# A change to a kernel

A Trainium2 kernel in Tile. Each change is traced through the code before it is run; then its result is given, and at the end why.

## The inputs

From the reference program:

~~~python
D_MODEL = 1024
BATCH = 1
SEQ = 1024
DEPTH = 1
DEC_BATCH = 8
DEC_SEQ = 4
PAST_LEN = 4096
PAGE_SIZE = 128
N_HEADS_A = 8
N_KV_A = 2
HD_A = 64
GROUP_A = N_HEADS_A // N_KV_A
WINDOW = 128
BLOCK = WINDOW
ROPE_THETA = 500000.0
ROPE_DIM = HD_A // 4
N_HEADS_R = 4
DK_R = 128
DV_R = 256
RET_CHUNK = 128
RET_THETA = 10000.0
D_FF = 3 * D_MODEL
CONV_W = 3
EPS = 1e-6
NEG_INF = -1e30
Q_A = N_HEADS_A * HD_A
KV_A = N_KV_A * HD_A
QK_R = N_HEADS_R * DK_R
V_R = N_HEADS_R * DV_R
D_IN = Q_A + 2 * KV_A + 2 * QK_R + 2 * V_R + 2 * D_MODEL
kernel_name = 'hybrid_swa_sink_retention_convffn_step'
_drawn_inputs = setup_inputs
def setup_inputs(seed: int = 0) -> dict:
    key = jax.random.key(seed)
    ks = jax.random.split(key, 20)
    F2 = 2 * D_FF
    def nrm(k, shape, scale):
        return jax.random.normal(k, shape, jnp.float32) * scale
    return {
        'x_prompt': nrm(ks[0], (BATCH, SEQ, D_MODEL), 1.0),
        'x_sample': nrm(ks[1], (DEC_BATCH, DEC_SEQ, D_MODEL), 1.0),
        'cache_k': nrm(ks[2], (DEPTH, DEC_BATCH, WINDOW, N_KV_A, HD_A), 1.0),
        'cache_v': nrm(ks[3], (DEPTH, DEC_BATCH, WINDOW, N_KV_A, HD_A), 1.0),
        'state_ret': nrm(ks[4], (DEPTH, DEC_BATCH, N_HEADS_R, DK_R, DV_R), 0.3),
        'state_conv': nrm(ks[5], (DEPTH, DEC_BATCH, CONV_W - 1, F2), 1.0),
        'w_in': nrm(ks[6], (DEPTH, D_MODEL, D_IN), D_MODEL ** -0.5),
        'attn_sinks': nrm(ks[7], (DEPTH, N_HEADS_A), 0.5),
        'w_a_proj': nrm(ks[8], (DEPTH, Q_A, D_MODEL), Q_A ** -0.5),
        'w_r_proj': nrm(ks[9], (DEPTH, V_R, D_MODEL), V_R ** -0.5),
        'w_o': nrm(ks[10], (DEPTH, D_MODEL, D_MODEL), D_MODEL ** -0.5),
        'g_pre_mix': 1.0 + nrm(ks[11], (DEPTH, D_MODEL), 0.05),
        'g_post_mix': 1.0 + nrm(ks[12], (DEPTH, D_MODEL), 0.05),
        'g_pre_ffn': 1.0 + nrm(ks[13], (DEPTH, D_MODEL), 0.05),
        'g_post_ffn': 1.0 + nrm(ks[14], (DEPTH, D_MODEL), 0.05),
        'w_up': nrm(ks[15], (DEPTH, D_MODEL, F2), D_MODEL ** -0.5),
        'conv_w': nrm(ks[16], (DEPTH, CONV_W, F2), CONV_W ** -0.5),
        'conv_b': nrm(ks[17], (DEPTH, F2), 0.01),
        'w_down': nrm(ks[18], (DEPTH, D_FF, D_MODEL), D_FF ** -0.5),
    }
def setup_inputs(seed=0):
    import zlib
    import numpy as np
    out = dict(_drawn_inputs(seed))
    spreads = {}
    factors = {'attn_sinks': 22.64, 'conv_b': 6.899}
    for name, (base, spread) in spreads.items():
        noise = np.random.default_rng([zlib.crc32(name.encode()), seed]).standard_normal(out[name].shape)
        drawn = base * np.exp(spread * noise) if base else spread * noise
        out[name] = __import__('jax').numpy.asarray(drawn.astype(out[name].dtype))
    for name, factor in factors.items():
        out[name] = (out[name] * factor).astype(out[name].dtype)
    return out
~~~

## The kernel

This version passes the check below. Parts that the changes do not touch are left out, as marked.

~~~python
import itertools
import numpy as np
from contextlib import ExitStack
import concourse.bass as bass
import concourse.tile as tile
from concourse import mybir
from concourse.masks import make_identity
F32 = mybir.dt.float32
F32R = mybir.dt.float32r
U32 = mybir.dt.uint32
AF = mybir.ActivationFunctionType
ALU = mybir.AluOpType
AX = mybir.AxisListType
PSUM = bass.MemoryType.PSUM
DRAM = bass.MemoryType.DRAM
P = 128
D = 1024
KD = D // P
SEQ = 1024
NB = 8
DB, DS = 8, 4
NS = DB * DS
T = NS + SEQ
SMP = 8
CHUNKS = [(0, 288), (288, 384), (672, 384)]
CTILES = [(8, 0, 1), (2, 3, 4), (5, 6, 7)]
LCHUNKS = [(0, 416), (416, 384), (800, 256)]
LTILES = [(8, 0, 1, 2), (3, 4, 5), (6, 7)]
PAST = 4096
DFF = 3072
F2 = 2 * DFF
NPAIR = DFF // P
SLICE = 4
EPS = 1e-6
NEG = -1e30
Q0, K0, V0, QR0, KR0, VR0, GR0, GA0, GM0 = (
    0, 512, 640, 768, 1280, 1792, 2816, 3840, 4864)
GAMMA = [1.0 - 2.0 ** (-5 - h) for h in range(4)]
DK_SCALE = 128.0 ** -0.5
def rows(tt):
    return NS if tt == SMP else P
def cols(tt):
    return slice(0, NS) if tt == SMP else slice(NS + P * tt, NS + P * tt + P)
def constants():
    f = np.float32
    pos = np.concatenate([np.tile(PAST + np.arange(DS), DB), np.arange(SEQ)]).astype(f)
# ... lines 47 to 55 left out
    rcos, rsin = np.cos(th).astype(f), np.sin(th).astype(f)
# ... lines 57 to 88 left out
A_SHUF = [i + 8 if i < 8 else (i - 8 if i < 16 else i) for i in range(32)]
R_SHUF = [i ^ 1 for i in range(32)]
NPRE = 3
N_T = 16
A11, A12, A22, S1, S2, S3, S4 = range(7)
PORD = (A11, A12, S2, S3, A22, S1, S4)
HW = T // 4
ROWS_A22 = [(0, NS), (NS, P), (NS + P, HW - NS - P), (2 * HW + 8, P), (2 * HW + 8 + P, P)]
ROWS_S4 = [(HW, P), (HW + P, P), (2 * HW - 8, 16)]
LASTP = [(0, 136, [(3 * HW, 8), (3 * HW + 8, P)]), (136, 128, [(3 * HW + 136, P)])]
NU = 6 * DB
UW = NU + 2 + SEQ
def trunk(ctx, tc, I, O):
    nc = tc.nc
    mult, add, sub = ALU.mult, ALU.add, ALU.subtract
    V, S, G, TE = nc.vector, nc.scalar, nc.gpsimd, nc.tensor
    ld, st = nc.sync, nc.gpsimd
    def pool(name, bufs=1, stack=None, side="right", **kw):
        if stack is not None:
            kw.update(side=side, reuse_waits="tile")
        return (stack or ctx).enter_context(tc.tile_pool(name=name, bufs=bufs, **kw))
# ... lines 110 to 113 left out
    gm_d = dram.tile([2 * KD, P, T], F32, name="gm_d")
    a_d = dram.tile([KD, P, T], F32, name="a_d")
    z_d = dram.tile([4, P, 7, 2, HW], F32, name="z_d")
    r_d = dram.tile([4, 1, P, KD, 2 * P], F32, name="r_d")
    new_d = dram.tile([2, NS, P], F32, name="new_d")
    qk_d = dram.tile([4, 2, P, T], F32, name="qk_d")
    gr_d = dram.tile([4, 2, P, T], F32, name="gr_d")
    v_d = dram.tile([4, NB + 1, P, 256], F32, name="v_d")
    x2_d = dram.tile([NB + 1, P, D], F32, name="x2_d")
    h_d = dram.tile([NPAIR, P, T], F32, name="h_d")
    t_d = dram.tile([NPAIR // 2, P, 4, 2, HW], F32, name="t_d")
    s_d = dram.tile([4, 3, P, KD, 2 * P], F32, name="s_d")
    cst = pool("cst")
    sml = pool("sml", 4)
    wraw = pool("wraw", 2)
    wsp = pool("wsp", 3)
    x_stack, t_stack, ps_stack, tr_stack, at_stack = (ExitStack() for _ in range(5))
    xpool = pool("xpool", stack=x_stack, side="left")
    tpool = pool("tpool", N_T, stack=t_stack, side="left")
    def ppool(name, bufs, stack):
        return pool(name, bufs, stack=stack, side="left", space=PSUM)
    def small_pools():
        return [ppool(n, b, ps_stack) for n, b in (("pmm", 2), ("pa", 3), ("pb", 2), ("pc1", 1))]
    pmm, pa, pb, pc1 = small_pools()
    def TT(name, shape=(P, T), dt=F32):
        return tpool.tile(list(shape), dt, name=name, tag="T")
    rt_stack, ph_stack, sm_stack = (ExitStack() for _ in range(3))
    rpool = pool("rpool", 3, stack=rt_stack)
    def RT(name):
        return rpool.tile([P, 384], F32, name=name, tag="rope")
    def pin(ins):
        tc.keep_in_program_order(ins)
    PIN = [False]
    def pinned(ins):
        if PIN[0]:
            pin(ins)
    def psum(pl, tag, dt=F32):
        return pl.tile([P, 512], dt, name="ps_" + tag, tag=tag)
    def ps_mm():
        return psum(pmm, "mm")
    def ps_a(dt=F32):
        return psum(pa, "a", dt)
    def ps_b(dt=F32):
        return psum(pb, "b", dt)
    def ps_c(dt=F32):
        return psum(pc1, "c", dt)
    def ps_8(j=0):
        return psum(p8, "mt"[j])
    def ps_t():
        return ps_8(1)
    ident = cst.tile([P, P], F32, name="ident")
    make_identity(nc, ident)
    mhalf = cst.tile([P, 16], F32, name="mhalf")
    G.memset(mhalf, -0.5)
    X = (xpool.tile([P, KD, T], F32R, name="xh"), xpool.tile([P, KD, T], F32R, name="xl"))
    def f32(ap):
        return ap.bitcast(F32)
    def ew(eng, out, in0, in1, op):
        if eng is V:
            pinned(V.scalar_tensor_tensor(out=out, in0=in0, scalar=1.0, in1=in1, op0=mult, op1=op))
        else:
            eng.tensor_tensor(out=out, in0=in0, in1=in1, op=op)
    def split(hi, lo, src, eng=None):
        pinned(S.copy(out=hi, in_=src))
        ew(eng or V, lo, src, f32(hi), sub)
    def weights(k, n, parts, where=None, eng=None, later=None):
        raw = wraw.tile([P, k, n], F32, name="w_raw", tag="raw")
        for dst, src in parts:
            ld.dma_start(out=dst(raw), in_=src)
        if where is not None:
            tag = {"tag": "T"} if where is tpool else {"bufs": 2}
            hi = where.tile([P, k, n], F32R, name="w_hiT", **tag)
            lo = where.tile([P, k, n], F32R, name="w_loT", **tag)
        else:
            hi = wsp.tile([P, k, n], F32R, name="w_hi", tag="hi")
            lo = wsp.tile([P, k, n], F32R, name="w_lo", tag="lo")
# ... lines 190 to 196 left out
    def wcols(w, c0, n, r0=0, k=KD, **kw):
        src = w[r0:r0 + k * P, c0:c0 + n].rearrange("(k p) n -> p k n", p=P)
        return weights(k, n, [(lambda r: r, src)], **kw)
    def mm3(ps, wh, wl, xh, xl, start, stop, **kw):
        TE.matmul(ps, wh, xh, start=start, stop=False, **kw)
        TE.matmul(ps, wh, xl, start=False, stop=False, **kw)
        TE.matmul(ps, wl, xh, start=False, stop=stop, **kw)
    def sample_cols(t):
        for i in range(2):
            G.tensor_copy(out=t[:, :, NS * i:NS * i + NS], in_=X[i][:, :, 0:NS])
    def actX(k, c0, n):
        return X[0][:, k, c0:c0 + n], X[1][:, k, c0:c0 + n]
    def gemm_chunk(w, act, c0, n, nk=KD, n0=0, ps=None):
        wh, wl = w
        ps = ps_mm() if ps is None else ps
        for k in range(nk):
            xh, xl = act(k, c0, n)
            mm3(ps[:, :n], wh[:, k, n0:n0 + P], wl[:, k, n0:n0 + P], xh, xl, k == 0, k == nk - 1)
        return ps[:, :n]
    def gemm(w, act, evac, nk=KD, n0=0):
        for ci, (c0, n) in enumerate(CHUNKS):
            evac(ci, c0, n, gemm_chunk(w, act, c0, n, nk, n0))
    def rsqrt_mean(ss, n, r, c, eps=EPS):
        ms = sml.tile([P, 16], F32, name="ms")
        pinned(V.tensor_scalar(out=ms[:r, :c], in0=ss, scalar1=1.0 / n, scalar2=eps, op0=mult, op1=add))
        rs = sml.tile([P, 16], F32, name="rs")
        G.tensor_tensor(out=rs[:r, :c], in0=ms[:r, :c], in1=mhalf[:r, :c], op=ALU.pow)
        return rs[:r, :c]
    def quad_sums(w, d, m, pt, kk, q, eng=None):
        eng = eng or V
        q = q[:, :, :2 * P]
        for u in range(2):
            r0, c0 = 1024 * pt + 512 * kk, (m + 4 * u) * P
            pin(ld.dma_start(out=q[:, :, u * P:u * P + P],
                             in_=w[r0:r0 + 512, c0:c0 + P].rearrange("(k p) n -> p k n", p=P)))
        a11, a12, a21, a22 = (q[:, r::2, u * P:u * P + P] for u in range(2) for r in range(2))
        ew(eng, a22, a21, a22, add)
        ew(V, a21, a11, a21, sub)
        ew(eng, a11, a22, a11, sub)
        ew(eng, a12, a12, a11, sub)
        st.dma_start(out=d[m, pt, :, 4 * kk:4 * kk + 4], in_=q)
    def down_sums(n, q, eng=None):
        quad_sums(w_down, s_d, n // 6, n // 2 % 3, n % 2, q, eng)
    def quad_weights(raw, w, d, p, c, pt):
# ... lines 241 to 249 left out
        hi = wsp.tile([P, KD, P], F32R, name="w_hi", tag="hi")
        lo = wsp.tile([P, KD, P], F32R, name="w_lo", tag="lo")
        split(hi, lo, raw)
        return hi, lo
    NSPL = [0]
    wx = {}
    def w_split(src, eng):
        NSPL[0] += 1
        if NSPL[0] % 7 == 0:
            t = wx["sum"].tile([P, 8, P], F32R, name="w7x")
        else:
            t = wsp.tile([P, 8, P], F32R, name="w7", tag=("hi", "lo")[NSPL[0] % 7 % 2])
        S.copy(out=t[:, 0:4], in_=src)
        ew(eng, t[:, 4:8], src, f32(t)[:, 0:4], sub)
        return t
    NRAW = [0]
    def pair_weights(w, c0, c1):
        r = []
        for c in (c0, c1):
            NRAW[0] += 1
            raw = (wx["raw"] if NRAW[0] % 3 == 0 else wraw).tile([P, KD, P], F32, name="w_raw", tag="raw")
            ld.dma_start(out=raw, in_=w[:, c:c + P].rearrange("(k p) n -> p k n", p=P))
            r.append(raw)
        return r[0][:, 0:4], r[0][:, 4:8], r[1][:, 0:4], r[1][:, 4:8]
    def pair_split(ws):
        a11, a12, a21, a22 = ws
        s1, s2 = [wx["sum"].tile([P, 4, P], F32, name="s%d" % q) for q in range(2)]
        yield w_split(a11, V)
        ew(V, s1, a21, a22, add)
        yield w_split(s1, V)
        ew(V, s2, s1, a11, sub)
        yield w_split(s2, V)
        yield w_split(a12, V)
        ew(V, a21, a11, a21, sub)
        yield w_split(a21, V)
        yield w_split(a22, V)
        ew(V, a12, a12, s2, sub)
        yield w_split(a12, V)
    def quad(j, r, half, a, b):
        c = (2 * j + half) * HW
        return [f32(x)[:, 4 * r:4 * r + 4, c + a:c + b] for x in X]
    def combos(j, a, b, tiles):
        b11, b12, b21, b22 = (quad(j, r, half, a, b) for r in range(2) for half in range(2))
        t2, t3, t = [x[:, :, a:b] for x in tiles]
        ew(V, t3, b22[0], b12[0], sub)
        ew(V, t, b22[1], b12[1], sub)
        ew(V, t3, t3, t, add)
        ew(V, t2, t3, b11[0], add)
        ew(V, t2, t2, b11[1], add)
        ew(V, t, b21[0], t2, sub)
        ew(V, t, t, b21[1], add)
    def t1(j, out, t2, eng):
        b22 = quad(j, 1, 1, 0, HW)
        ew(eng, out, b22[0], t2, sub)
        ew(eng, out, out, b22[1], add)
    def b12_X(j):
        c = (2 * j + 1) * HW
        return X[0][:, 0:4, c:c + HW], X[1][:, 0:4, c:c + HW]
    def xop(ex, p, j, k):
        if (p, j) in ex:
            return ex[p, j][0][:, k], ex[p, j][1][:, k]
        r, half = {A11: (0, 0), A12: (1, 0), S1: (0, 1), S4: (1, 1)}[p]
        c = (2 * j + half) * HW
        return X[0][:, 4 * r + k, c:c + HW], X[1][:, 4 * r + k, c:c + HW]
    def seven(ws, ex, bank, dst, evict, after=None, prime=False):
# ... lines 315 to 366 left out
    def load_x(dst, tt):
        return ld.dma_start(out=dst, in_=xs_in if tt == SMP else xp[tt * P:(tt + 1) * P, :])
    def to_X(src, tt, psf, qs=None):
        n, c = rows(tt), cols(tt)
        per = min(KD, 512 // n)
        for q in range(KD // per) if qs is None else qs:
            ps = psf()
            for k in range(per):
                TE.transpose(ps[:, k * n:(k + 1) * n],
                             src[:, (per * q + k) * P:(per * q + k + 1) * P], ident[:n, :n])
            v = ps[:, :per * n].rearrange("p (k t) -> p k t", k=per)
            split(X[0][:, per * q:per * q + per, c], X[1][:, per * q:per * q + per, c], v)
    def bcast(vec, name):
        t = TT(name, (P, D))
        ld.dma_start(out=t, in_=vec.partition_broadcast(P))
        return t
    def rope(ps, c0, n, mask, cosT, sinT, out):
        sh = RT("sh")
        V.stream_shuffle(sh[:, :n], ps, mask)
        t1 = RT("t1") if out is None else out
        V.tensor_tensor(out=t1[:, :n], in0=ps, in1=cosT[:, c0:c0 + n], op=mult)
        V.tensor_tensor(out=sh[:, :n], in0=sh[:, :n], in1=sinT[:, c0:c0 + n], op=mult)
        V.tensor_tensor(out=t1[:, :n], in0=t1[:, :n], in1=sh[:, :n], op=add)
        return t1[:, :n]
    def norm_load(tt):
        xt = (TT("xt", (P, D)) if tt in (SMP, 0, 1) else p0.tile([P, D], F32, name="xt", bufs=2))[:rows(tt)]
        pin(load_x(xt, tt))
        return xt
    def norm_square(xt):
        n = xt.shape[0]
        xn = p0.tile([P, D], F32, name="xn", bufs=3)[:n]
        ss = sml.tile([P, 1], F32, name="ss")[:n]
        pinned(S.activation(xn, xt, AF.Square, accum_out=ss))
        return xn, ss
    def norm_scale(xn, xt, r, g, n=slice(0, D)):
        pinned(V.scalar_tensor_tensor(out=xn[:, n], in0=xt[:, n], scalar=r, in1=g, op0=mult, op1=mult))
    def norm_in(tt, xt=None):
        n = rows(tt)
        xt = norm_load(tt) if xt is None else xt
        xn, ss = norm_square(xt)
        norm_scale(xn, xt, rsqrt_mean(ss, D, n, 1), g_pre[:n])
        PIN[0] = False
        to_X(xn, tt, ps_a)
    attp = pool("attp", 1, stack=at_stack)
    p0 = pool("p0", 1, stack=ph_stack)
    g_row = p0.tile([1, D], F32, name="g_row")
    one = p0.tile([1, P], F32, name="one")
# ... lines 414 to 417 left out
    g_pre = p0.tile([P, D], F32, name="g_pre")
# ... lines 419 to 422 left out
    kv8 = attp.tile([P, 2, 2, P], F32, name="kv8")
    kT8 = attp.tile([P, NS], F32, name="kT8")
    qs8 = attp.tile([P, 2, 4, NS], F32, name="qs8")
# ... lines 426 to 460 left out
    def q_weights(j, **kw):
        def src(c0):
            return w_in[:, c0:c0 + 64].rearrange("(k p) n -> p k n", p=P)
        return weights(KD, P, [(lambda r: r[:, :, 0:64], src(64 * j)),
                               (lambda r: r[:, :, 64:128], src(256 + 64 * j))], **kw)
    def ev_q(j):
        def ev(ci, c0, n, ps):
            t = rope(ps, c0, n, A_SHUF, acos, asin, None)
            for v in range(2):
                a, b = halves[v], halves[1 - v]
                q = qS[j][v]
                S.activation(q[a, c0:c0 + n], t[a], AF.Copy, scale=0.125)
                V.scalar_tensor_tensor(out=q[b, c0:c0 + n], in0=t[a], scalar=0.125,
                                       in1=f32(q[a, c0:c0 + n]), op0=mult, op1=sub)
                if ci == 0:
                    S.activation(qs8[a, v, j, :], t[a, 0:NS], AF.Copy, scale=0.125)
        return ev
    kS = [[TT("kS%d%d" % (s, v), dt=F32R) for v in range(2)] for s in range(2)]
    vS = [TT("vS%d" % v, (P, NB, P), F32R) for v in range(2)]
    qS = [[TT("qS%d%d" % (j, v), dt=F32R) for v in range(2)] for j in range(2)]
    vraw = TT("vraw", (P, NB, P))
    acos, asin = TT("acos"), TT("asin")
    wk, wv = [], []
    units = [(wcols(w_in, K0, P, later=wk), ev_k), (wcols(w_in, V0, P, later=wv), ev_v)]
# ... lines 485 to 491 left out
    def gain(hf):
        pin(S.copy(out=g_pre[:, hs[hf]], in_=gps[hf]))
# ... lines 494 to 514 left out
    for tt in CTILES[1]:
        norm_in(tt)
    units.append((q_weights(0, eng=G), ev_q(0)))
    units.append((q_weights(1, where=tpool, eng=G), ev_q(1)))
    for ci, (c0, n) in enumerate(CHUNKS):
        for tt in CTILES[2] if ci == 1 else ():
# ... lines 521 to 525 left out
    def AT(name, shape, dt=F32, **kw):
        return ap.tile(list(shape), dt, name=name, **kw)
# ... lines 528 to 533 left out
    V.tensor_tensor(out=dv, in0=vraw[:, 1:], in1=vraw[:, :NB - 1], op=sub)
# ... lines 535 to 546 left out
        G.tensor_copy(out=sinkc[32 * g:32 * g + 32, :], in_=sink[32 * g:32 * g + 32, g::4])
# ... lines 548 to 552 left out
    def attn_pair(jp, blk):
        c = cols(blk)
        comb = AT("comb", (P, 4, P + 1), bufs=2)
        G.tensor_copy(out=comb[:, :, P:].rearrange("p (v j) o -> p v (j o)", v=2),
                      in_=sink.rearrange("p (v a j) -> p a v j", v=2, a=2)[:, jp])
        for v in range(2):
# ... lines 559 to 566 left out
            S.copy(out=cj, in_=cur)
            V.copy_predicated(out=cj, mask=up, data=ps[:, :, :P] if blk else negt.broadcast_to([P, 2, P]))
        negm = sml.tile([P, 4], F32, name="negm")
        V.tensor_reduce(out=negm, in_=comb, axis=AX.X, op=ALU.max, negate=True)
        den = sml.tile([P, 4], F32, name="den")
# ... lines 572 to 574 left out
        V.reciprocal(out=den, in_=den)
# ... lines 576 to 582 left out
        if blk:
            pc = AT("pc", (P, 2, 4, P), F32R, bufs=2)
            for s in range(2):
                V.tensor_tensor(out=pc[:, s], in0=f32(ph[:, s]), in1=tri.broadcast_to([P, 4, P]), op=mult)
        po = ps_c().rearrange("p (v g q) -> p v g q", v=2, g=2)
        tmp = AT("pvt", (P, 2, P))
# ... lines 589 to 599 left out
    for j in range(2, 4):
        qS.append([TT("qS%d%d" % (j, v), dt=F32R) for v in range(2)])
    for blk in range(NB):
        attn_pair(0, blk)
# ... lines 604 to 606 left out
    for blk in range(NB):
        attn_pair(1, blk)
    smask, cvt, ckT = TT("smask"), TT("cvt", (P, DB, P)), TT("ckT", (P, DB * P))
    ld.dma_start(out=smask, in_=I["smask"])
    ld.dma_start(out=cvt, in_=I["cache_v"][0].rearrange("b r k d -> r b (k d)"))
# ... lines 612 to 615 left out
    for v in range(2):
        sc = TT("sc", (P, T + 1))
        lq = qs8[:, v].rearrange("p g t -> p (g t)")
        for c0, n, rhs in ((0, 512, ckT[:, 0:512]), (512, 512, ckT[:, 512:]), (SEQ, NS, kT8)):
# ... lines 620 to 622 left out
        G.tensor_copy(out=sc[:, T:], in_=sinkc[:, v:v + 1])
        negm = sml.tile([P, 1], F32, name="negm8")
        V.tensor_reduce(out=negm, in_=sc, axis=AX.X, op=ALU.max, negate=True)
        den = sml.tile([P, 4], F32, name="den")[:, :1]
        S.activation(sc, sc, AF.Exp, bias=negm, accum_out=den)
        V.reciprocal(out=den, in_=den)
        V.tensor_scalar(out=sc, in0=sc, scalar1=den, scalar2=None, op0=mult)
        pT = AT("pT", (P, DB, P), tag="pc", bufs=2)
        for q in range(2):
# ... lines 632 to 652 left out
    pq = ppool("pq", 1, ps_stack)
# ... lines 654 to 657 left out
    def quarters(t):
        return t.rearrange("p (k x) -> p k x", k=4)
    def actA(k, c0, n):
        return qS[k][0][:, c0:c0 + n], qS[k][1][:, c0:c0 + n]
    def attn_proj(mm):
        def src(r0):
            return w_a[r0:r0 + 256, 256 * mm:256 * mm + 256].rearrange("(g d) n -> d g n", d=64)
        w = weights(4, 256, [(lambda r: r[0:64], src(0)), (lambda r: r[64:128], src(256))])
        for half in range(2):
            y = p2.tile([P, T], F32, name="y_a", bufs=2)
            for c0, n in CHUNKS[1:] + CHUNKS[:1]:
                S.copy(out=y[:, c0:c0 + n], in_=gemm_chunk(w, actA, c0, n, 4, half * P, ps_a()))
            st.dma_start(out=gm_d[2 * mm + half], in_=y)
    ex1 = {}
    def x_sums(j):
        b12 = b12_X(j)
        t2, t3, t, u1 = tiles = [p2.tile([P, 4, HW], F32, name="ts%d" % q) for q in range(4)]
        combos(j, 0, HW, tiles[:3])
        t1(j, u1, t2, V)
        split(*b12, u1)
        for p, src in ((S2, t2), (S3, t3), (A22, t)):
            ex1[p, j] = [TT("ex", (P, 4, HW), F32R) for _ in range(2)]
            split(*ex1[p, j], src)
    for mm in range(4):
# ... lines 682 to 686 left out
    def ST(name, shape, dt=F32, **kw):
        return rp.tile(list(shape), dt, name=name, **kw)
    def of_half(d, j):
        return d.rearrange("i p t -> p i t")[:, :, 2 * HW * j:2 * HW * (j + 1)]
    def both(t):
        return t.rearrange("p (i c) -> p i c", i=2)
    def over(t, j):
        return t[:, 2 * HW * j:2 * HW * (j + 1)].rearrange("p (i c) -> p i c", i=1).broadcast_to([P, 2, 2 * HW])
    def post_qk(h):
        def post(j, o):
            sh = TT("sh")
            V.stream_shuffle(sh, o, R_SHUF)
            G.tensor_tensor(out=both(o), in0=both(o), in1=over(rcos, j), op=mult)
            V.tensor_tensor(out=both(sh), in0=both(sh), in1=over(rsin, j), op=mult)
            ew(G, o, o, sh, add)
            st.dma_start(out=of_half(qk_d[h], j), in_=both(o))
        return post
    def post_gate(h):
        def post(j, o):
            S.activation(o, o, AF.Silu)
            st.dma_start(out=of_half(gr_d[h], j), in_=both(o))
        return post
    def post_ga(m):
        def post(j, o):
            y = TT("ya")
            ld.dma_start(out=both(y), in_=of_half(gm_d[m:m + 2], j))
            S.activation(o, o, AF.Sigmoid)
            ew(V, o, o, y, mult)
            st.dma_start(out=of_half(a_d[m:m + 2], j), in_=both(o))
        return post
    def post_gm(m):
        def post(j, o):
            st.dma_start(out=of_half(gm_d[KD + m:KD + m + 2], j), in_=both(o))
        return post
    pairs = [(QR0 + P * h, KR0 + P * h, post_qk(h)) for h in range(4)]
    pairs += [(GR0 + 256 * h, GR0 + 256 * h + P, post_gate(h)) for h in range(4)]
    pairs += [(GA0 + m * P, GA0 + m * P + P, post_ga(m)) for m in range(0, KD, 2)]
    pairs += [(GM0 + m * P, GM0 + m * P + P, post_gm(m)) for m in range(0, KD, 2)]
    def in_ahead(n):
        ws = pair_split(pair_weights(w_in, *pairs[n][:2]))
        return itertools.chain([next(ws) for _ in range(NPRE)], ws)
    PW = [in_ahead(0)]
    def in_pair(n):
        ws, post, ops = PW[0], pairs[n][2], {}
        for j in range(2):
            o = TT("pair")
            c11, c12, c21, c22 = (o[:, HW * i:HW * i + HW] for i in range(4))
            bk = [psum(pq, "q%d" % b)[:, :HW] for b in range(3)]
            for p in (A11, S1, S2, A12, S3, A22, S4):
                t = ops[p] = next(ws) if j == 0 else ops[p]
                ps = bk[{A11: 0, A12: 0, S2: 1, S3: 1, A22: 1, S1: 2, S4: 2}[p]]
                if p == S2:
                    if n == j == 0:
                        TE.matmul(ps, t[:, 0], xop(ex1, p, j, 0)[0], start=True, stop=True)
                    S.copy(out=ps, in_=bk[0])
                for k in range(4):
                    xh, xl = xop(ex1, p, j, k)
                    mm3(ps, t[:, k], t[:, 4 + k], xh, xl, p in (A11, S1) and k == 0, k == 3,
                        skip_group_check=p not in (A11, S1))
                if p in (A12, S1, S2, A22):
                    S.copy(out={A12: c11, S1: c22, S2: c12, A22: c21}[p], in_=ps)
                elif p != A11:
                    c = c22 if p == S3 else c12
                    V.tensor_tensor(out=c, in0=ps, in1=c, op=add)
            if j == 1 and n + 1 < len(pairs):
                PW[0] = in_ahead(n + 1)
            post(j, o)
    rcos, rsin = ST("rcos", (P, T)), ST("rsin", (P, T))
    ld.dma_start(out=rcos, in_=I["rcos"])
    ld.dma_start(out=rsin, in_=I["rsin"])
    oeps = wx["sum"].tile([P, 2, 4], F32, name="oeps")
    kdec = wx["sum"].tile([P, 2, 4], F32, name="kdec")
    bm = ST("bm", (P, DB))
    for nm, t in (("oeps", oeps), ("kdec", kdec), ("bm", bm)):
        ld.dma_start(out=t, in_=I[nm])
    q8 = ST("q8", (P, 2 * NS * (DB + 1)), F32R)
    G.memset(f32(q8), 0.0)
    QD = 2 * NS + DS
    q8d = [q8[:, NS * i:NS * i + QD * DB].rearrange("p (b x) -> p b x", x=QD)[:, :, 0:DS]
           for i in range(2)]
    z8 = wx["sum"].tile([P, 4, 2, NS], F32, name="z8")
    def rep(a):
        return a.rearrange("p (o t) -> p o t", o=1).broadcast_to([P, 4, NS])
    def finish(po, n, s, h):
        ssq = sml.tile([P, 1], F32, name="ss")[:n]
        o = ST("o", (P, 256), bufs=2)[:n]
        S.activation(o, po[:n, :256], AF.Square, accum_out=ssq)
        r = rsqrt_mean(ssq, 256, n, 1, oeps[:n, s, h:h + 1])
        S.mul(o, po[:n, :256], r)
        return o
    def turn(ps, o):
        n = o.shape[0]
        for e in range(2):
            TE.transpose(ps[:, 256 + e * P:256 + e * P + n], o[:, e * P:(e + 1) * P], ident[:n, :n])
        return ps[:, 256:512].rearrange("p (e t) -> p e t", e=2)[:, :, :n]
    def sample(h):
        gS = float(GAMMA[h] ** 4)
        dm = ST("dm", (P, P), bufs=2)
        ld.dma_start(out=dm, in_=I["dmask"][:, h, 1])
        qk8 = ST("qk8", (P, 2, NS), bufs=2)
        ld.dma_start(out=qk8, in_=qk_d[h].rearrange("i p t -> p i t")[:, :, :NS])
        vs = ST("vs8", (P, 256), bufs=2)[:NS]
        ld.dma_start(out=vs, in_=v_d[h, SMP, :NS])
        r8 = ST("r8", (P, 2, P), bufs=2)
        for i in range(2):
            S.copy(out=r8[:, i, :].rearrange("p (o t) -> p o t", o=4), in_=rep(qk8[:, i]))
        v8 = ST("v8", (P, 256), F32R, bufs=2)
        S.copy(out=v8[0:32], in_=vs)
        S.copy(out=v8[64:96], in_=vs)
        V.tensor_tensor(out=v8[32:64], in0=vs, in1=f32(v8)[0:32], op=sub)
        V.tensor_tensor(out=v8[96:128], in0=vs, in1=f32(v8)[0:32], op=sub)
        ps = ps_a()
        TE.matmul(ps[:, :P], r8[:, 1, :], r8[:, 0, :], start=True, stop=True)
        TE.transpose(ps[:, P:2 * P], r8[:, 1, :], ident)
        t8 = ST("t8", (P, 2, P))
        V.tensor_tensor(out=t8[:, 0], in0=ps[:, :P], in1=dm, op=mult)
        S.mul(t8[:, 1], ps[:, P:2 * P], kdec[:, 1, h:h + 1])
        h8 = ST("h8", (P, 2, P), F32R)
        S.copy(out=h8[:, 0:2], in_=t8)
        V.tensor_tensor(out=h8[64:, 0:2], in0=t8[64:], in1=f32(h8)[64:, 0:2], op=sub)
        split(*q8d, qk8[:, 0].rearrange("p (b t) -> p b t", t=DS))
        pt = ps_b()
        po = pt[:2 * NS, :256]
        TE.matmul(po, h8[:, 0, 0:2 * NS], v8, start=True, stop=False)
        for bb in range(0, DB, 2):
            s0 = ST("s0", (P, 2, 256), bufs=2)
            ld.dma_start(out=s0, in_=I["state_ret"][0, bb:bb + 2, h].rearrange("b k e -> k b e"))
            s0s = ST("s0s", (P, 2, 2, 256), F32R)
            split(s0s[:, 0], s0s[:, 1], s0)
            for b in range(2):
                q = q8[:, 2 * NS * (bb + b):2 * NS * (bb + b + 1)]
                for s in range(2):
                    TE.matmul(po, q, s0s[:, s, b], start=False, stop=bb + b == DB - 1 and s == 1)
            pk = ps_a()
            for b in range(2):
                kb = ST("kb", (P, P), F32R, bufs=2)
                V.tensor_scalar(out=kb, in0=f32(h8)[:, 1], scalar1=bm[:, bb + b:bb + b + 1],
                                scalar2=None, op0=mult)
                TE.matmul(pk[:, 256 * b:256 * b + 256], kb, v8, start=True, stop=True)
            V.scalar_tensor_tensor(out=s0, in0=s0, scalar=gS,
                                   in1=pk.rearrange("p (b e) -> p b e", b=2), op0=mult, op1=add)
            st.dma_start(out=O["ret_sample"][0, bb:bb + 2, h].rearrange("b k e -> k b e"), in_=s0)
        os8 = ST("o", (P, 256), bufs=2)[:NS]
        S.copy(out=os8, in_=po[NS:2 * NS])
        V.tensor_tensor(out=os8, in0=po[0:NS], in1=os8, op=add)
        S.copy(out=z8[:, h], in_=turn(pt, finish(os8, NS, 1, h)))
    for h in range(4):
        in_pair(h)
        sample(h)
    in_pair(4)
    for nm in "kv":
        pin(st.dma_start(out=O[nm + "_sample"][0].rearrange("b r k d -> b r (k d)")[:, 0:P - DS, :],
                         in_=I["cache_" + nm][0].rearrange("b r k d -> b r (k d)")[:, DS:P, :]))
    ph_stack.close()
    rp = pool("rp", 1, stack=ph_stack)
    def halves_of(t):
        return t.rearrange("p (j x c) -> p j x c", j=2, x=2)
    def z_sums(h, z, j):
        b11, b12, b21, b22 = (z[:, HW * i:HW * i + HW] for i in range(4))
        t1, t2, t3, t4 = (q[:, i] for q in (ST("zt", (P, 4, HW), bufs=2),) for i in range(4))
        ew(V, t1, b12, b11, sub)
        ew(V, t3, b22, b12, sub)
        ew(V, t2, b22, t1, sub)
        ew(V, t4, b21, t2, sub)
        for i, t in enumerate((t1, t2, t3, t4)):
            st.dma_start(out=z_d[h, :, 3 + i, j], in_=t)
        if h < 3:
            st.dma_start(out=z_d[h, :, 0, j], in_=b11)
            st.dma_start(out=z_d[h, :, 1, j], in_=b21)
        st.dma_start(out=z_d[h, :, 2, j], in_=b22)
    zlast = []
    def head(h):
        gL = float(GAMMA[h] ** 128)
        dm = ST("dm", (P, P))
        ld.dma_start(out=dm, in_=I["dmask"][:, h, 0])
        gt = []
        for j in range(2):
            gt.append(TT("z"))
            ld.dma_start(out=both(gt[j]), in_=of_half(gr_d[h], j))
        g = both(gt[0])[:, :, 0:NS]
        V.tensor_tensor(out=g, in0=g, in1=z8[:, h], op=mult)
        if h == 3:
            zlast.extend(gt)
        state = sts = qk2 = None
        for tt in range(NB):
            if tt % 2 == 0:
                qk2 = ST("qk2", (P, 2, 2 * P), bufs=2)
                c = NS + P * tt
                ld.dma_start(out=qk2, in_=qk_d[h].rearrange("i p t -> p i t")[:, :, c:c + 2 * P])
            q, k = (qk2[:, i, P * (tt % 2):P * (tt % 2) + P] for i in range(2))
            raw = ST("v_raw", (P, 256), bufs=2)
            ld.dma_start(out=raw, in_=v_d[h, tt])
            vt = ST("vt", (P, 2, 256), F32R, bufs=2)
            vh, vl = vt[:, 0], vt[:, 1]
            split(vh, vl, raw)
            ps = ps_a()
            TE.matmul(ps[:, :P], k, q, start=True, stop=True)
            TE.transpose(ps[:, P:2 * P], k, ident)
            s32 = ST("s32", (P, P))
            V.tensor_tensor(out=s32, in0=ps[:, :P], in1=dm, op=mult)
            sT = ST("sT", (P, 2, P), F32R, bufs=2)
            split(sT[:, 0], sT[:, 1], s32)
            kt = ST("kt", (P, 2, P), F32R, bufs=2)
            S.mul(kt[:, 0], ps[:, P:2 * P], kdec[:, 0, h:h + 1])
            V.scalar_tensor_tensor(out=kt[:, 1], in0=ps[:, P:2 * P], scalar=kdec[:, 0, h:h + 1],
                                   in1=f32(kt)[:, 0], op0=mult, op1=sub)
            pt = ps_b()
            po = pt[:, :256]
            mm3(po, sT[:, 0], sT[:, 1], vh, vl, True, tt == 0)
            if tt:
                qs = ST("qs", (P, 2, P), F32R)
                split(qs[:, 0], qs[:, 1], q)
                mm3(po, qs[:, 0], qs[:, 1], sts[:, 0], sts[:, 1], False, True)
            pk = ps[:, 256:]
            mm3(pk, kt[:, 0], kt[:, 1], vh, vl, True, True)
            ns_ = ST("state", (P, 256), bufs=2)
            if tt:
                V.scalar_tensor_tensor(out=ns_, in0=state, scalar=gL, in1=pk, op0=mult, op1=add)
            else:
                V.tensor_copy(out=ns_, in_=pk)
            state = ns_
            if tt < NB - 1:
                sts = ST("sts", (P, 2, 256), F32R, bufs=2)
                split(sts[:, 0], sts[:, 1], state)
            else:
# ... lines 912 to 914 left out
            while a < NS + P * tt + P:
                j = a // (2 * HW)
                b = min(NS + P * tt + P, 2 * HW * (j + 1))
                g = both(gt[j])[:, :, a - 2 * HW * j:b - 2 * HW * j]
                V.tensor_tensor(out=g, in0=tr_[:, :, a - NS - P * tt:b - NS - P * tt], in1=g, op=mult)
                a = b
            if tt < 3:
                q_ = ST("zt", (P, 4, HW), bufs=2)
                down_sums(20 + h, q_, G) if tt == 2 else quad_sums(w_r, r_d, h, 0, tt, q_, G)
            if tt in (4, NB - 1):
                z_sums(h, gt[tt // 5], tt // 5)
    for h in range(4):
        head(h)
        if h < 3:
            in_pair(5 + h)
    for n in range(8, len(pairs) - 1):
        in_pair(n)
    ZP = [(r, j, half) for j in range(2) for half in range(2) for r in range(2)]
    ZN = [0, 1, 2, 3, 4, 5, 6, 7, 0, 1, 2, 3, 6, 7]
    def z_place(n):
        r, j, half = ZP[ZN[n]]
        c = (2 * j + half) * HW
        return [x[:, 4 * r:4 * r + 4, c:c + HW] for x in X]
    def load_z(n, raw):
        if n >= 2 * len(PORD):
            return
        p, j = PORD[n // 2], n % 2
        op = {A11: 0, A12: 1, S4: 2, S1: 3, S2: 4, S3: 5, A22: 6}[p]
        nk = 3 if p in (A11, A12) else 4
        ins = st.dma_start(out=raw[:, :nk], in_=z_d[:nk, :, op, j].rearrange("k p c -> p k c"))
        if n < 4:
            pin(ins)
        split(*(x[:, :nk] for x in z_place(n)), raw[:, :nk])
        if nk == 3:
            split(*(x[:, 3] for x in z_place(n)), zlast[j][:, 2 * HW * op:2 * HW * op + HW])
    in_pair(len(pairs) - 1)
    for n in range(4):
        load_z(n, ST("zt", (P, 4, HW), bufs=2) if n < 2 else TT("z_raw", (P, 4, HW)))
    ph_stack.close()
    sm_stack.close()
    ps_stack.close()
    tr = pool("tr", 1, stack=tr_stack)
    wop = pool("wop", 1, stack=ph_stack)
    gpool = pool("apool", 2, stack=ph_stack)
    p8 = ppool("p8", 4, ps_stack)
    Gr = [TT("Gr%d" % m) for m in range(KD)]
    def load_zt(n):
        load_z(n, tr.tile([P, 4, HW], F32, name="t%d" % (n % 3)))
    for n in range(4, 8):
        load_zt(n)
    def merge(m, half):
        ga = [gpool.tile([P, 2, HW], F32, name=q) for q in ("g_in", "a_in")]
        for t, d in zip(ga, (gm_d[KD + m], a_d[m])):
            ld.dma_start(out=t, in_=halves_of(d)[:, :, half])
        S.activation(ga[0], ga[0], AF.Sigmoid)
        v = halves_of(Gr[m])[:, :, half]
        V.tensor_tensor(out=v, in0=v, in1=ga[0], op=mult)
        V.tensor_tensor(out=v, in0=v, in1=ga[1], op=add)
    def z_done(p, m, j, ps):
# ... lines 974 to 976 left out
        elif p == A12:
            S.copy(out=c11, in_=ps)
        elif p == S2:
            V.tensor_tensor(out=c12, in0=ps, in1=c22, op=add)
        elif p in (S3, S1):
# ... lines 982 to 989 left out
    def merged_to_X(half):
        for j in range(2):
            c = (2 * j + half) * HW
            for k in range(KD):
                split(X[0][:, k, c:c + HW], X[1][:, k, c:c + HW], Gr[k][:, c:c + HW])
    def z_weights(n):
        return quad_weights(wraw.tile([P, KD, P], F32, name="w_raw", tag="raw"), w_r, r_d, PORD[n // 2],
                            n % 2, 0)
    wo, zb = [], {}
    wnext = z_weights(0)
    for pi, p in enumerate(PORD):
# ... lines 1001 to 1019 left out
        for m in {0: (0,), 1: (1,), 2: (2,), 3: (3, 4), 4: (5,), 5: (6,), 6: (7,)}.get(pi, ()):
            wo.append(weights(1, D, [(lambda r: r[:, 0], w_o[m * P:(m + 1) * P, :])],
                              [wop, wop, tpool, tpool, tpool, tpool, tpool, None][m]))
    merged_to_X(1)
    g_post = bcast(I["g_post_mix"][0], "g_post")
    g_ffn = bcast(I["g_pre_ffn"][0], "g_ffn")
    xs8 = TT("ms8", (P, KD, 2 * NS), F32R)
    sample_cols(xs8)
    J1B = NS + 7 * P - 3 * HW
    raws = {j: [tr.tile([P, 4, HW], F32, name="t%d" % q) for q in range(3)] for j in range(1)}
    for tt in [0, 4, SMP, 1, 2, 3, 5, 6, 7]:
        r_ = rows(tt)
        xt = TT("xt2", (P, D))[:r_]
        load_x(xt, tt)
        c = cols(tt)
        o = TT("o_t", (P, D))[:r_]
        ms = TT("m_t", (P, D))[:r_] if tt == SMP else None
        s2 = sml.tile([P, 2], F32, name="s2")[:r_]
        pss = []
        for hf in range(2):
# ... lines 1040 to 1052 left out
            S.activation(o[:, n], ps[:r_], AF.Square, accum_out=s2[:, hf:hf + 1])
            pss.append(ps)
        V.tensor_tensor(out=s2[:, 0:1], in0=s2[:, 0:1], in1=s2[:, 1:2], op=add)
        r = rsqrt_mean(s2[:, 0:1], D, r_, 1)
        for hf in range(2):
            n = slice(512 * hf, 512 * hf + 512)
            V.scalar_tensor_tensor(out=o[:, n], in0=pss[hf][:r_], scalar=r, in1=g_post[:r_, n],
                                   op0=mult, op1=mult)
        V.tensor_tensor(out=xt, in0=xt, in1=o, op=add)
        st.dma_start(out=x2_d[tt, :r_], in_=xt)
        s1 = sml.tile([P, 1], F32, name="ss")[:r_]
        S.activation(o, xt, AF.Square, accum_out=s1)
        r = rsqrt_mean(s1, D, r_, 1)
        V.scalar_tensor_tensor(out=o, in0=xt, scalar=r, in1=g_ffn[:r_], op0=mult, op1=mult)
        to_X(o, tt, ps_t)
        if tt == 3:
# ... lines 1069 to 1076 left out
    u3p.tile([P, 208], F32, name="below_u", bufs=1)
    fup = pool("fup", 2, stack=f_stack, side="left")
    ex = {(p, j): [e[:, i] for e in (epool.tile([P, 2, 4, HW], F32R, name="ex%d%d" % (p, j), tag="ex"),) for i in range(2)]
          for p, j in ((S2, 0), (S3, 0), (A22, 0), (S2, 1), (S3, 1), (A22, 1))}
    wx["sum"], wx["raw"] = wsum, u3p
    def extra(j, a, b):
        t2, t3, t = [x[:, :, a:b] for x in raws[j]]
        for p, src in ((S2, t2), (S3, t3), (A22, t)):
            split(ex[p, j][0][:, :, a:b], ex[p, j][1][:, :, a:b], src)
    fconst = fcp.tile([P, 1056], F32, name="fconst")
# ... lines 1087 to 1091 left out
    def smp(a):
        return a.rearrange("p (b t) -> p b t", t=DS)
    def u_dst(u, g, j, half):
        a = (2 * j + half) * HW
        return u[:, g, NU + 2 + max(a - NS, 0):NU + 2 + a + HW - NS]
    def u_tile(i):
        u = fup.tile([P, 2, UW], F32, name="u_ext")
        us = u[:, :, :NU].rearrange("p g (b x) -> p g b x", x=6)
        G.memset(u[:, :, NU:NU + 2], 0.0)
        for g in range(2):
            G.tensor_copy(out=us[:, g, :, 0:2], in_=csn[:, g, i, :].rearrange("p (b w) -> p b w", w=2))
        return u, us
    def evict(u, us, g, j, half, ps):
        if j == half == 0:
            S.copy(out=us[:, g, :, 2:6], in_=smp(ps[:, :NS]))
            ps = ps[:, NS:]
        S.copy(out=u_dst(u, g, j, half), in_=ps)
    ahead = {}
    def prepare(i):
        ws = pair_split(pair_weights(w_up, i * P, (NPAIR + i) * P))
        u, us = u_tile(i)
        ahead[i] = itertools.chain([next(ws) for _ in range(NPRE)], ws), u, us
    def pair(i):
        ws, u, us = ahead.pop(i)
        def after(p):
            for n in LOADS.get(p, ()):
                load_h(n)
        seven(ws, ex, lambda j, b: ps_8(j), lambda g, j, half: u_dst(u, g, j, half),
              lambda g, j, half, ps: evict(u, us, g, j, half, ps), after if i == NPAIR - 1 else None)
        return u, us
    XS = []
    for p in (A11, S1, A12, S4):
        r, half = {A11: (0, 0), A12: (1, 0), S1: (0, 1), S4: (1, 1)}[p]
        for j in range(2):
            c = (2 * j + half) * HW
            XS.append([X[s][:, 4 * r:4 * r + 4, c:c + HW] for s in range(2)])
    NH = 6 * len(PORD)
    def load_h(n):
# ... lines 1130 to 1136 left out
        else:
            src = t_d[4 * pt:4 * pt + 4, :, (S2, S3, A22, S1).index(p), j]
        nk = 3 if n in (4, 5) else 4
        raw = tr.tile([P, 4, HW], F32, name="t%d" % (n % 3))[:, :nk]
# ... lines 1141 to 1145 left out
    def conv(i, u, us):
        G.tensor_copy(out=cpr[:, :, :, i].rearrange("p w g -> p g w"), in_=u[:, :, UW - 2:UW])
# ... lines 1148 to 1150 left out
        for g in range(2):
            c = fp.tile([P, T], F32, name="c_out", bufs=3)
# ... lines 1153 to 1156 left out
            for t in (1, 0):
                V.scalar_tensor_tensor(out=c8, in0=us[:, g, :, t:t + 4], scalar=sc[t], in1=c8,
                                       op0=mult, op1=add)
                V.scalar_tensor_tensor(out=c[:, NS:], in0=u[:, g, NU + t:NU + t + SEQ], scalar=sc[t],
                                       in1=c[:, NS:], op0=mult, op1=add)
            if g == 0:
                S.activation(c, c, AF.Gelu_apprx_tanh)
# ... lines 1164 to 1172 left out
        t23, t41 = (tr.tile([P, 4, HW], F32, name="t%d" % q) for q in range(2))
# ... lines 1174 to 1180 left out
    def eight(i):
        u, us = u_tile(i)
        for g in range(2):
            w = wcols(w_up, (g * NPAIR + i) * P, P)
            for j in range(2):
                for half in range(2):
                    ps = gemm_chunk(w, actX, (2 * j + half) * HW, HW, ps=ps_8(j))
                    evict(u, us, g, j, half, ps)
        return u, us
    plain = [eight(0)]
    extra(0, 0, HW)
    raws[1] = [tr.tile([P, 4, HW], F32, name="t%d" % q) for q in range(3)]
    tmp = fp.tile([P, T], F32, name="c_out", bufs=3).rearrange("p (k x) -> p k x", k=4)
# ... lines 1194 to 1201 left out
    LOADS = {A11: (0, 1), S1: (2, 3), A12: (4, 5), S4: (6, 7)}
# ... lines 1203 to 1205 left out
    for i in range(len(plain), NPAIR):
# ... lines 1207 to 1212 left out
        if i < NPAIR - 2:
            down_sums(i - 2, tr.tile([P, 4, HW], F32, name="t2"))
        done = u
    def down_weights(p, c, pt):
        raw = (wraw if p == A11 and c == 0 else fd).tile([P, KD, P], F32, name="w_raw", tag="raw", bufs=2 if p == A11 and c == 0 else 4)
        return quad_weights(raw, w_down, s_d, p, c, pt)
# ... lines 1219 to 1227 left out
    acc = {m: fd.tile([P, T], F32, name="acc%d" % m) for m in (4, 5, 6, 7, 0, 1, 2, 3)}
    def load_x2(r0, n):
        x2 = fd.tile([P, D], F32, name="x2", bufs=3)[:n]
        src = x2_d[SMP, :NS] if r0 == 0 else x2_d.rearrange("t p d -> (t p) d")[r0 - NS:r0 - NS + n]
        ld.dma_start(out=x2, in_=src)
        return x2
    def final(r0, n, x2, end=False):
        dst = ys if r0 == 0 else O["y_prompt"][0, r0 - NS:r0 - NS + n]
        y = fp.tile([P, D], F32, name="y", tag="c_out", bufs=3)[:n]
        s2 = sml.tile([P, 2], F32, name="s2")[:n]
# ... lines 1238 to 1245 left out
        V.tensor_tensor(out=s2[:, 0:1], in0=s2[:, 0:1], in1=s2[:, 1:2], op=add)
# ... lines 1247 to 1257 left out
    def norm(n, end=False):
        for _ in range(n):
            i = rdone[0]
            rdone[0] += 1
            final(*rws[i], x2s[i], end)
            if i + 3 < len(rws):
                x2s.append(load_x2(*rws[i + 3]))
    def C(m, u, j, half):
        c = (2 * j + half) * HW
        return acc[m + 4 * u][:, c:c + HW]
    def finish(p, m, j, ps):
        c12, c22 = C(m, 0, j, 1), C(m, 1, j, 1)
        if p == A11:
            S.copy(out=c22, in_=ps)
        elif p == A12:
            S.copy(out=C(m, 0, j, 0), in_=ps)
        elif p == S2:
            V.tensor_tensor(out=c12, in0=ps, in1=c22, op=add)
        elif p in (S3, S1):
            V.tensor_tensor(out=c22, in0=ps, in1=c22, op=add)
        elif p == A22:
            V.tensor_tensor(out=C(m, 1, j, 0), in0=ps, in1=c22, op=add)
        if p in (S1, S4):
            V.tensor_tensor(out=c12, in0=ps, in1=c12, op=add)
    banks = {}
    def products(p, c, pt, js, ms=(0, 1), w=None, a=0, n=HW):
        hi, lo = down_weights(p, c, pt) if w is None else w
# ... lines 1285 to 1298 left out
    for pi, p in enumerate(PORD[:-1]):
        if p == A22:
            g_pf = fd.tile([P, D], F32, name="g_pf")
# ... lines 1302 to 1327 left out
        V.tensor_tensor(out=c12, in0=banks[1, 1, 1], in1=c12, op=add)
# ... lines 1329 to 1334 left out
_INS = ["x_prompt", "x_sample", "cache_k", "cache_v", "state_ret", "state_conv", "w_in",
        "attn_sinks", "w_a_proj", "w_r_proj", "w_o", "g_pre_mix", "g_post_mix", "g_pre_ffn",
        "g_post_ffn", "w_up", "conv_w", "conv_b", "w_down"]
_OUTS = [("y_prompt", (1, 1024, 1024)), ("y_sample", (8, 4, 1024)),
# ... lines 1339 to 1342 left out
def build(arrays):
    import concourse.bacc as bacc
    nc = bacc.Bacc("TRN2", target_bir_lowering=False, num_devices=1)
    ins = {k: nc.dram_tensor("in_" + k, a.shape, mybir.dt.from_np(a.dtype),
                             kind="ExternalInput").ap() for k, a in arrays.items()}
    outs = {k: nc.dram_tensor("out_" + k, s, F32, kind="ExternalOutput").ap() for k, s in _OUTS}
    with tile.TileContext(nc, schedule_with_timeline_sim=True) as tc:
        with ExitStack() as ctx:
            trunk(ctx, tc, ins, outs)
    return nc
def lay_in(inputs):
    a = {k: np.ascontiguousarray(inputs[k]) for k in _INS}
    w = np.concatenate([a.pop("conv_w")[0], a.pop("conv_b")])
    a["cwT"] = np.ascontiguousarray(w.reshape(4, 2, NPAIR, P).transpose(3, 1, 0, 2).reshape(P, 192))
    c = a.pop("state_conv")[0].reshape(2 * DB, 2, NPAIR, P)
    a["ctxT"] = np.ascontiguousarray(c.transpose(3, 1, 2, 0).reshape(P, 768))
    a["ckT"] = np.ascontiguousarray(a["cache_k"][0].transpose(2, 3, 0, 1).reshape(P, DB * P))
    a.update(constants())
    return a
def lay_out(got):
    got["conv_prompt"] = got["conv_pT"].reshape(P, 2, F2 // P).transpose(1, 2, 0).reshape(1, 1, 2, F2)
    got["conv_sample"] = (got["conv_sT"].reshape(P, F2 // P, 2 * DB).transpose(2, 1, 0)
                          .reshape(1, DB, 2, F2))
    return tuple(np.ascontiguousarray(got[k]) for k in
                 ("y_prompt", "y_sample", "k_prompt", "v_prompt", "ret_prompt", "conv_prompt",
                  "k_sample", "v_sample", "ret_sample", "conv_sample"))
def kernel(**inputs):
    from concourse.bass_utils import run_bass_kernel_spmd
    arrays = lay_in(inputs)
    nc = build(arrays)
    r = run_bass_kernel_spmd(nc, [{"in_" + k: a for k, a in arrays.items()}], core_ids=[0])
    return lay_out({k: r.results[0]["out_" + k] for k, _ in _OUTS})
~~~

## The check

Each version is built for the chip and then run in the instruction-level simulator with its race detector on. The run must end, and the outputs must be finite and agree with the reference within bounds. A version can fail by a data race, a semaphore race, a deadlock, NaN or inf, wrong values, a read of memory that it has not written, or a refusal by the build. The simulator fills memory that was never written with NaN and refuses most reads of bytes that still belong to an earlier tile. Tile gives a tile its slot at its first write; tiles of one tag take their slots in the order in which the code first writes them, while other ready work may be reordered; a deadlock over slots is found when the kernel is built.

## Change 1, to the kernel above

~~~diff
--- before.py
+++ after.py
@@ -690,15 +690,15 @@
         return d.rearrange("i p t -> p i t")[:, :, 2 * HW * j:2 * HW * (j + 1)]
     def both(t):
         return t.rearrange("p (i c) -> p i c", i=2)
-    def over(t, j):
-        return t[:, 2 * HW * j:2 * HW * (j + 1)].rearrange("p (i c) -> p i c", i=1).broadcast_to([P, 2, 2 * HW])
     def post_qk(h):
         def post(j, o):
-            sh = TT("sh")
-            V.stream_shuffle(sh, o, R_SHUF)
-            G.tensor_tensor(out=both(o), in0=both(o), in1=over(rcos, j), op=mult)
-            V.tensor_tensor(out=both(sh), in0=both(sh), in1=over(rsin, j), op=mult)
-            ew(G, o, o, sh, add)
+            c, d = (t[:, 2 * HW * j:2 * HW * (j + 1)] for t in (rcos, rsin))
+            for i in range(2):
+                sh, x = ST("sh", (P, 2 * HW)), both(o)[:, i]
+                V.stream_shuffle(sh, x, R_SHUF)
+                ew(G, x, x, c, mult)
+                ew(V, sh, sh, d, mult)
+                ew(G, x, x, sh, add)
             st.dma_start(out=of_half(qk_d[h], j), in_=both(o))
         return post
     def post_gate(h):
@@ -708,7 +708,7 @@
         return post
     def post_ga(m):
         def post(j, o):
-            y = TT("ya")
+            y = ST("zt", (P, T), bufs=2)
             ld.dma_start(out=both(y), in_=of_half(gm_d[m:m + 2], j))
             S.activation(o, o, AF.Sigmoid)
             ew(V, o, o, y, mult)
@@ -725,7 +725,7 @@
     def in_ahead(n):
         ws = pair_split(pair_weights(w_in, *pairs[n][:2]))
         return itertools.chain([next(ws) for _ in range(NPRE)], ws)
-    PW = [in_ahead(0)]
+    PW, PEND = [in_ahead(0)], []
     def in_pair(n):
         ws, post, ops = PW[0], pairs[n][2], {}
         for j in range(2):
@@ -743,6 +743,8 @@
                     xh, xl = xop(ex1, p, j, k)
                     mm3(ps, t[:, k], t[:, 4 + k], xh, xl, p in (A11, S1) and k == 0, k == 3,
                         skip_group_check=p not in (A11, S1))
+                if p == S2:
+                    flush()
                 if p in (A12, S1, S2, A22):
                     S.copy(out={A12: c11, S1: c22, S2: c12, A22: c21}[p], in_=ps)
                 elif p != A11:
@@ -750,6 +752,10 @@
                     V.tensor_tensor(out=c, in0=ps, in1=c, op=add)
             if j == 1 and n + 1 < len(pairs):
                 PW[0] = in_ahead(n + 1)
+            PEND.append((post, j, o))
+    def flush():
+        while PEND:
+            post, j, o = PEND.pop(0)
             post(j, o)
     rcos, rsin = ST("rcos", (P, T)), ST("rsin", (P, T))
     ld.dma_start(out=rcos, in_=I["rcos"])
@@ -785,7 +791,7 @@
         ld.dma_start(out=dm, in_=I["dmask"][:, h, 1])
         qk8 = ST("qk8", (P, 2, NS), bufs=2)
         ld.dma_start(out=qk8, in_=qk_d[h].rearrange("i p t -> p i t")[:, :, :NS])
-        vs = ST("vs8", (P, 256), bufs=2)[:NS]
+        vs = ST("vs8", (P, 256))[:NS]
         ld.dma_start(out=vs, in_=v_d[h, SMP, :NS])
         r8 = ST("r8", (P, 2, P), bufs=2)
         for i in range(2):
@@ -832,8 +838,10 @@
         S.copy(out=z8[:, h], in_=turn(pt, finish(os8, NS, 1, h)))
     for h in range(4):
         in_pair(h)
+        flush()
         sample(h)
     in_pair(4)
+    flush()
     for nm in "kv":
         pin(st.dma_start(out=O[nm + "_sample"][0].rearrange("b r k d -> b r (k d)")[:, 0:P - DS, :],
                          in_=I["cache_" + nm][0].rearrange("b r k d -> b r (k d)")[:, DS:P, :]))
@@ -843,7 +851,7 @@
         return t.rearrange("p (j x c) -> p j x c", j=2, x=2)
     def z_sums(h, z, j):
         b11, b12, b21, b22 = (z[:, HW * i:HW * i + HW] for i in range(4))
-        t1, t2, t3, t4 = (q[:, i] for q in (ST("zt", (P, 4, HW), bufs=2),) for i in range(4))
+        t1, t2, t3, t4 = (q[:, i] for q in (quarters(ST("zt", (P, T), bufs=2)),) for i in range(4))
         ew(V, t1, b12, b11, sub)
         ew(V, t3, b22, b12, sub)
         ew(V, t2, b22, t1, sub)
@@ -919,7 +927,7 @@
                 V.tensor_tensor(out=g, in0=tr_[:, :, a - NS - P * tt:b - NS - P * tt], in1=g, op=mult)
                 a = b
             if tt < 3:
-                q_ = ST("zt", (P, 4, HW), bufs=2)
+                q_ = quarters(ST("zt", (P, T), bufs=2))
                 down_sums(20 + h, q_, G) if tt == 2 else quad_sums(w_r, r_d, h, 0, tt, q_, G)
             if tt in (4, NB - 1):
                 z_sums(h, gt[tt // 5], tt // 5)
@@ -927,6 +935,7 @@
         head(h)
         if h < 3:
             in_pair(5 + h)
+            flush()
     for n in range(8, len(pairs) - 1):
         in_pair(n)
     ZP = [(r, j, half) for j in range(2) for half in range(2) for r in range(2)]
@@ -948,8 +957,9 @@
         if nk == 3:
             split(*(x[:, 3] for x in z_place(n)), zlast[j][:, 2 * HW * op:2 * HW * op + HW])
     in_pair(len(pairs) - 1)
+    flush()
     for n in range(4):
-        load_z(n, ST("zt", (P, 4, HW), bufs=2) if n < 2 else TT("z_raw", (P, 4, HW)))
+        load_z(n, quarters(ST("zt", (P, T), bufs=2)) if n < 2 else TT("z_raw", (P, 4, HW)))
     ph_stack.close()
     sm_stack.close()
     ps_stack.close()
~~~

### Trace

1. The hunks, in order.
- `post_qk`: rope now runs per feature tile `i` on [128, 528] views; `sh` moves from tag "T" (`tpool`) to `ST("sh")` in `rp`, one buffer; `over` is removed.
- `post_ga`: `y` moves from tag "T" to `ST("zt", (P, T), bufs=2)`.
- `PEND` is added.
- `flush()` is called after the S2 matmuls, before `S.copy` out of bank q1.
- `post(j, o)` is deferred through `PEND`; `flush` is defined.
- `vs8` goes from 2 buffers to 1.
- `flush()` after `in_pair(0..3)` and `in_pair(4)`.
- `z_sums`, `q_`: "zt" is allocated as (P, T) and viewed through `quarters`.
- `flush()` after `in_pair(5..7)`, none inside the loop over pairs 8 to 14.
- `flush()` after `in_pair(15)`; `load_z` takes `quarters(ST("zt"...))`.

2. Constants. T = 32 + 1024 = 1056, HW = 264, 2·HW = 528. `pairs` holds 16 entries: 0–3 qk, 4–7 gate, 8–11 ga, 12–15 gm. `quarters` of [128, 1056] gives [128, 4, 264], the old shape, 4224 bytes either way. All "zt" allocations now agree on shape and on `bufs=2`.

3. Rope arithmetic. `both(o)[:, i]` is columns 0:528 or 528:1056 of `o`, that is c11,c12 or c21,c22. `c`, `d` are columns 528j to 528j+528 of `rcos`, `rsin`, which is what `over` broadcast over `i`. `ew(V, sh, sh, d, mult)` is (sh·1.0)·d. `ew(G, x, x, c, mult)` overwrites `x` after the shuffle reads it; Tile tracks that write-after-read on the tile. The result x·cos + shuffle(x)·sin equals the old one. All operands are SBUF starting at partition 0, legal for GpSimd and in one quadrant for VectorE. `rcos`, `rsin` are loaded before `in_pair(0)` is called.

4. One buffer for `sh`. Trip i=0: written by the shuffle, read last by `ew(G, x, x, sh, add)`. Trip i=1 waits for that release. That add depends only on work traced earlier, so no cycle forms. The posts of pairs 0–3 all run while the first `rp` is open.

5. Does every post still run once, with finished data? In `in_pair(n)`, j=0: the flush at S2 drains whatever came before; the entry (post, 0, o) is appended after S4. At j=1 the flush at S2 runs post(0, o0), whose seven products are all traced. Entry (post, 1, o1) waits for the explicit `flush()` or for the next pair's j=0 S2. Each entry carries its own `post`, `j`, `o`, so pair n+1 does not substitute its closure. Pairs 8–14 drain at the next pair's S2; pair 15 drains at the explicit flush. 32 entries in, 32 out.

6. DRAM reads against deferred stores.
- `sample(h)` reads `qk_d[h]`: `flush()` precedes it.
- `head(0)` reads `gr_d[0]`, written by pair 4: flushed after `in_pair(4)`. `head(h+1)` reads `gr_d[h+1]` from pair 5+h: flushed by the new line.
- `merge` reads `gm_d[KD + m]` and `a_d[m]`, after the last flush.
- `post_ga` reads `gm_d[m:m + 2]`, stored by `attn_proj` in the loop before `ST` is defined, whose body is left out.
Every read is traced after its store.

7. Pool lifetimes. `ST` resolves `rp` when the post runs. The flush after `in_pair(4)` comes before `ph_stack.close()`, and gate posts allocate nothing. The ga posts run under the second `rp`; the last, pair 11 j=1, runs in `in_pair(12)`, well before the second close.

8. PSUM neighbours. The flush sits between the S2 matmuls into `bk[1]` and `S.copy(out=c12, in_=ps)`. No post touches PSUM; the accumulation flags and the seed `S.copy(out=ps, in_=bk[0])` keep their places. ScalarE gains a Silu or Sigmoid ahead of that copy, on the previous `o`, which needs nothing traced later.

9. Tag "zt" slots. Two buffers; users in order: `q_`, `z_sums` in `head`, eight `y` tiles, then `load_z` 0 and 1. The last `z_sums(3, ·, 1)` tile is released by its stores; each `y` by `ew(V, o, o, y, mult)`. `y` is written whole by its DMA (2×528) before the read. No tile waits on a later one.

10. Tag "T", 16 slots: does deferral overfill it? Long-lived during `in_pair`: `ex1`, 3 products × 2 halves × 2 = 12 tiles, read until pair 15. During pairs 0–7 the deferred form holds `o0` and `o1`: 14, with `sh` moved out. In `head(h)`, `gt` adds 2 with no `o` pending: 14. After `head(3)`, `zlast` keeps 2 until `load_z`: 14, plus two `o` = 16. The first write of the new `o` is `S.copy` to c22 at S1, before the flush at S2, so both are live; the third `o` needs the first released, and its post was traced one half earlier. This fits exactly, and only because `y` left the tag. Any further long-lived "T" tile would leave no slot for the second `o` until the first is released. The old code held 12 + 2 + `o` + `ya` = 16 at the same place and passes, so at most 14 are long-lived there; this bound confirms the count despite the lines left out. At the end `TT("z_raw")` twice follows the flush, needing releases that are already traced.

11. Cross-queue cycle? New `o` (pair n+1, j=0) needs the slot of pair n j=0, released by an `st` store traced in pair n j=1. That store needs ScalarE, VectorE and an `ld` load of `y`, all traced before the new write. The `y` load needs a "zt" slot freed two posts earlier. Weight tiles of `in_ahead(n + 1)` are now traced before post(1) rather than also before it: in the old code `in_ahead` preceded `post` too, so only the remaining `next(ws)` calls change relative place, and the first three products of j=0 use the three prefetched. No edge points forward.

12. `vs8` with one buffer. `vs` is loaded, then read by two copies and two subtractions in the same `sample(h)`; the next head's load waits for that release.

13. Space. First `rp`: `sh` adds 528 × 4 = 2112 bytes, `vs8` gives back 1024; net +1088 per partition. Second `rp`: unchanged. The total cannot be formed, since the pool contents are partly left out; the printed lines show no overflow.

14. Weighing. No fault follows from the printed lines. The riskiest new accesses are the second live `o` in tag "T", at 16 of 16 slots, closed by `y = ST("zt", (P, T), bufs=2)`, and the read of `gr_d` in `head`, closed by the added `flush()` calls. The remaining risk is the 1088-byte growth, then a slot deadlock. The forecast is a pass.

Verdict before the run: it passes the check (chance of passing: 77 in 100).

### Result

The version passed the check.

## Why change 1 passed

A near version deadlocked:

~~~text
DeadlockException: Deadlock detected!
Tile ya_7729 (needed by I-7730, InstDMACopy from kernel.py::712) is waiting for a slot of tag 'T' of pool 'tpool' (bufs=16); all of that tag's slots are held by ex_3554, ex_3555, ex_3558, ex_3559, ex_3562, ex_3563, ex_3581, ex_3582, ex_3585, ex_3586, ex_3589, ex_3590, pair_7578, pair_7687, z_7168, z_7170.
Tile ps_q0_7919 (needed by I-7922, InstMatmult from kernel.py::201) is waiting for a slot of tag 'q0' of pool 'pq' (bufs=1); all of that tag's slots are held by ps_q0_7805.
Tile ps_q2_7921 (needed by I-7934, InstMatmult from kernel.py::201) is waiting for a slot of tag 'q2' of pool 'pq' (bufs=1); all of that tag's slots are held by ps_q2_7807.
[cut]
~~~

From that version to this one (the hunks that bear on the fault; 5 others are left out):

~~~diff
--- before.py
+++ after.py
@@ -709,5 +709,5 @@
     def post_ga(m):
         def post(j, o):
-            y = TT("ya")
+            y = ST("zt", (P, T), bufs=2)
             ld.dma_start(out=both(y), in_=of_half(gm_d[m:m + 2], j))
             S.activation(o, o, AF.Sigmoid)
~~~

The tightest place is tag "T" of `tpool`, 16 slots. Tile gives a slot at the first write and frees it after the last access. With posts deferred through `PEND`, the next `o` is first written at S1 (`S.copy` into c22), before the `flush()` at S2 runs the previous post, so two "pair" tiles are live. After `head(3)` the count is 12 `ex` + 2 `zlast` + 2 "pair" = 16.

The near version kept `y = TT("ya")`. Its message lists those holders: twelve `ex`, `pair_7578`, `pair_7687`, `z_7168`, `z_7170`, with `ya_7729` waiting as a seventeenth. Per the code, the older "pair" tile is released only after `ew(V, o, o, y, mult)`, which needs `ya`; the newer one needs `S.copy` into c12, traced behind the flush, and its own post; `ex` and `z` are read later still. The waits on `q0` and `q2` likely follow from that stall. The build found it, so no program existed.

`y = ST("zt", (P, T), bufs=2)` closes it: `y` takes a slot in `rp`, freed by the multiply two posts earlier (for the first two `y` tiles, by the stores of `z_sums` in `head(3)`). In the original kernel `TT("ya")` fit because the post ran at once: 12 + 2 + 1 + 1 = 16. The new `y` alone, without the other differing lines: not run.

The trace in hindsight. Step 10 decided it: 12 + 2 + 2 = 16, fitting because `y` left the tag; the near run's holder list matches. One clause of step 11 is false: "only the remaining `next(ws)` calls change relative place". A11, S1 and S2 do use the three prefetched weights (`NPRE` = 3), and the flush follows S2, so the `next(ws)` calls for A12, S3, A22 and S4 stay after the previous pair's post(1), as before; none changes place. Steps 6 (`attn_proj` loop), 10 (other "T" tiles) and 13 (space total) rested on left-out lines. The pass settles the 1088-byte growth and the slot deadlock for the build, nothing about the chip.

To carry over. When an epilogue is deferred into the next iteration, recount the live tiles of every tag it uses at the point where the deferred code runs: long-lived tiles, both outputs and the epilogue's temporaries, against `bufs`.
